# A change to a kernel

A Trainium2 kernel in raw Bass. Each change is traced through the code before it is run; then its result is given, and at the end why.

## The inputs

From the reference program:

~~~python
D_MODEL = 1024
BATCH = 1
SEQ = 256
DEPTH = 2
N_MIXERS = 2
N_A_LAYERS = (DEPTH + 1) // 2
N_B_LAYERS = DEPTH // 2
N_HEADS = 16
HEAD_DIM = 64
N_KV_HEADS = 4
GROUP = N_HEADS // N_KV_HEADS
IDX_HEADS = 8
IDX_DIM = 64
TOPK_MAX = 256
Q_BLOCK = 128
Q_W = N_HEADS * HEAD_DIM
KV_W = N_KV_HEADS * HEAD_DIM
IQ_W = IDX_HEADS * IDX_DIM
DSA_WIDTHS = (Q_W, KV_W, KV_W, IQ_W, IDX_DIM, IDX_HEADS)
DSA_IN = sum(DSA_WIDTHS)
DSA_SPLITS = tuple(int(s) for s in np.cumsum(DSA_WIDTHS)[:-1])
RWKV_HEAD = 64
RWKV_HEADS = D_MODEL // RWKV_HEAD
DECAY_LORA = 64
AAA_LORA = 64
GATE_LORA = 160
GN_EPS = 64e-5
D_FF = 2816
N_MOD = 9
RMS_EPS = 1e-6
kernel_name = "hybrid_dsa_rwkv7_macaron_adaln"
~~~

The reference program's inputs, by name, type and shape:

~~~text
x: float32 [1, 256, 1024]
c: float32 [1, 1024]
ada_w: float32 [2, 1024, 9216]
ada_b: float32 [2, 9216]
ffn_w_gu: float32 [2, 2, 1024, 5632]
ffn_w_down: float32 [2, 2, 2816, 1024]
dsa_w_in: float32 [1, 1024, 2120]
dsa_q_norm: float32 [1, 64]
dsa_k_norm: float32 [1, 64]
dsa_ik_norm: float32 [1, 64]
dsa_w_out: float32 [1, 1024, 1024]
rwkv_mu: float32 [1, 6, 1024]
rwkv_w_rkv: float32 [1, 3, 1024, 1024]
rwkv_w0: float32 [1, 1024]
rwkv_w1: float32 [1, 1024, 64]
rwkv_w2: float32 [1, 64, 1024]
rwkv_a0: float32 [1, 1024]
rwkv_a1: float32 [1, 1024, 64]
rwkv_a2: float32 [1, 64, 1024]
rwkv_g1: float32 [1, 1024, 160]
rwkv_g2: float32 [1, 160, 1024]
rwkv_k_k: float32 [1, 1024]
rwkv_k_a: float32 [1, 1024]
rwkv_r_k: float32 [1, 16, 64]
rwkv_ln_w: float32 [1, 1024]
rwkv_ln_b: float32 [1, 1024]
rwkv_w_out: float32 [1, 1024, 1024]
~~~

## The kernel

This version passes the check below. Parts that the changes do not touch are left out, as marked.

~~~python
import itertools
from contextlib import ExitStack
import concourse.bass as bass
from concourse import mybir
P = 128
F32 = mybir.dt.float32
F32R = mybir.dt.float32r
BF16 = mybir.dt.bfloat16
ALU = mybir.AluOpType
ACT = mybir.ActivationFunctionType
AX = mybir.AxisListType
RMS_EPS = 1e-6
def trunk(nc, a, out):
    SEQ, D = a["x"].shape[1:]
    TT = SEQ // P
    KD = D // P
    FF = a["ffn_w_down"].shape[2]
    FB = 256
    NB = FF // FB
    HD = 64
    QH = a["dsa_w_out"].shape[1] // HD
    KVH = 4
# ... lines 23 to 25 left out
    CH = 32
    NC = SEQ // CH
    RH = a["rwkv_r_k"].shape[1]
    WA, GL = a["rwkv_w1"].shape[2], a["rwkv_g1"].shape[2]
# ... lines 30 to 34 left out
    HALF = 512
# ... lines 36 to 40 left out
    ADA_FRONT = 4
# ... lines 42 to 48 left out
    with ctx:
# ... lines 50 to 52 left out
        def sem(name):
            return ctx.enter_context(nc.semaphore(name))
        top = {"at": -(-nc.sbuf_base // 64) * 64}
        def place(name, shape, dt=F32, at=None):
            size = 1
            for n in shape[1:]:
                size *= n
            size *= 2 if dt == BF16 else 4
            start = top["at"] if at is None else at
            t = nc.alloc_sbuf_tensor_at(name, shape, dt, offset=start)
            if at is None:
                top["at"] = -(-(start + size) // 32) * 32
            return t
# ... lines 66 to 71 left out
        mods = place("mods", [P, HV, HALF])
        h = place("h", [P, TT, D])
# ... lines 74 to 80 stand in the diff
        stat = place("stat", [P, 16])
        masks = place("masks", [P, 2, P])
        chunk_masks = place("chunk_masks", [P, 2, CH])
# ... lines 84 to 86 left out
        chunk_decay = place("chunk_decay", [P, KD, NC])
# ... lines 88 to 90 left out
        dn_at = top["at"]
# ... lines 92 to 97 left out
        hid = place("hid", [P, TT, FB])
# ... lines 99 to 101 left out
        xn = place("xn", [P, 2, HALF])
# ... lines 103 to 119 left out
        r0 = mods_at
        K1 = 1024
        gu_at = gu_hi_at
        gl_at = gu_hi_at + 32 * K1
        raw2_at = raw_at + 16 * K1
# ... lines 125 to 131 left out
        mix_w = place("mix_w", [P, KD, SEQ], at=gu_at + 24 * K1)
        mix_a = place("mix_a", [P, KD, SEQ], at=gl_at + 24 * K1)
        mix_g = place("mix_g", [P, KD, SEQ], at=r0)
# ... lines 135 to 142 stand in the diff
        keep = place("keep", [P, KD * SEQ], at=dn_at + 48 * K1)
        cum = place("cum", [P, KD, SEQ], at=r0 + 8 * K1)
# ... lines 145 to 151 stand in the diff
        v_tok = place("v_tok", [P, TT, D], at=r0)
        r_tok = place("r_tok", [P, TT, HALF], at=dn_at + 28 * K1)
        inv = place("inv", [P, TT, RH, CH], at=dn_at + 8 * K1)
        Aak = place("ak", [P, TT, RH, CH], at=dn_at + 12 * K1)
        inv_in = place("inv_in", [P, CH, CH], at=dn_at + 16 * K1)
        inv_out = place("inv_out", [P, CH, CH], at=dn_at + 20 * K1)
        inv_tmp = place("inv_tmp", [P, CH * CH], at=dn_at + 24 * K1)
# ... lines 159 to 170 stand in the diff
        gn_sq = place("gn_sq", [P, D], at=dn_at + 20 * K1)
        S_part = place("S_part", [P, KD, HD], at=dn_at + 24 * K1)
        S = [place("S_0", [P, KD, HD], at=r0 + 16 * K1), place("S_1", [P, KD, HD], at=r0 + 18 * K1)]
# ... lines 174 to 185 left out
        probs = [place("probs_0", [P, 4, SEQ], at=r0), place("probs_1", [P, 4, SEQ], at=r0 + 4 * K1),
                 place("probs_2", [P, 4, SEQ], at=xT_at + 12 * K1)]
# ... lines 188 to 191 left out
        bank = [ctx.enter_context(nc.psum_tensor(f"bank{i}", [P, HALF], F32)) for i in range(8)]
        acc = [[bank[0], bank[1]], [bank[2], bank[3]]]
        G = [bank[4], bank[5]]
        TB = [bank[6], bank[7]]
        consts = sem("consts")
# ... lines 197 to 266 left out
        wa_hid_ready = sem("wa_hid_ready")
# ... lines 268 to 272 left out
        rk_ready = sem("rk_ready")
        bonus_ready = sem("bonus_ready")
        bonus_out = sem("bonus_out")
        tok_out = sem("tok_out")
# ... lines 277 to 285 left out
        wt_ready = sem("wt_ready")
        wt_out = sem("wt_out")
        u_mm = sem("u_mm")
        u_ready = sem("u_ready")
        s_mm = sem("s_mm")
        s_ready = sem("s_ready")
        ys_ready = sem("ys_ready")
        g_out = sem("g_out")
        pairs_mm = sem("pairs_mm")
        pairs_out = sem("pairs_out")
        turned = sem("turned")
# ... lines 297 to 301 left out
        proj_out = sem("proj_out")
# ... lines 303 to 308 left out
        m_hi = sem("m_hi")
# ... lines 310 to 315 stand in the diff
        ffn_gu = a["ffn_w_gu"].rearrange("l j (k p) (g c) -> l j p k g c", p=P, g=2)
# ... lines 317 to 319 left out
        DSA_IN = [(2048, DSA_SMALL, lambda t: z_small[:, t, :]), (3 * HALF, HALF, lambda t: z[:, t, 3 * HALF:4 * HALF]),
# ... lines 321 to 323 left out
        GROUPS = [(2, "ik", None, 0), (0, "iq", 0, 0), (1, "iq", 1, 0), (0, "q", 0, 0), (1, "q", 1, 0), (7, "k", 0, 0),
# ... lines 325 to 354 left out
            return x.rearrange("p (j e c) -> p j e c", e=2, c=HD)[:, :, e, :]
# ... lines 356 to 364 stand in the diff
            return x.rearrange("p (j o e c) -> p j o e c", o=2, e=2, c=HD)[:, :, o, e, :]
        def dram_block(i, t, c):
            rows = slice((4 * t + c) * RH, (4 * t + c + 1) * RH)
# ... lines 368 to 372 left out
        def _(sp):
            x = a["x"].rearrange("b (t p) d -> p (b t) d", p=P)
            sp.dma_start(ccol[:], a["c"].rearrange("b (k p) -> p (b k)", p=P)).then_inc(c_in, 16)
            sp.wait_ge(consts, 1)
# ... lines 377 to 472 left out
            def ffn(f):
# ... lines 474 to 493 left out
                    sp.wait_ge(d_done[1], f * NB)
# ... lines 495 to 500 stand in the diff
                sp.wait_ge(ada_step, (36 - ADA_FRONT) * KD)
                sp.wait_ge(d_done[1], 3 * NB)
                for name, dst in (("rwkv_w1", w1), ("rwkv_a1", a1)):
                    sp.dma_start(dst[:], a[name][0].rearrange("(k p) n -> p k n", p=P)).then_inc(lora1_in, 16)
# ... lines 505 to 509 left out
                sp.dma_start(kk_row[:], a["rwkv_k_k"].broadcast_to([P, D])).then_inc(ln_in, 16)
# ... lines 511 to 519 left out
                sp.wait_ge(mix_split, 6)
# ... lines 521 to 526 stand in the diff
                for c in range(4):
# ... lines 528 to 533 stand in the diff
            ffn(1)
# ... lines 535 to 544 left out
        @block.gpsimd
# ... lines 546 to 556 stand in the diff
                    pool.wait_ge(made, counts[t])
# ... lines 558 to 585 left out
        def _(pe):
# ... lines 587 to 597 left out
            def front_total(j):
                pe.wait_ge(front_step, sum(KD - n for n in ON_PE[:j + 1]))
                nc.tensor.matmul(TB[j % 2][:], ones[:], front_acc[j % 2], start=False, stop=True).then_inc(ada_sum, 1)
            def ffn_total(f, b):
# ... lines 602 to 604 left out
                nc.tensor.matmul(TB[0][:], ones_r[:], acc_lo[:], start=False, stop=True).then_inc(ada_sum, 1)
            def turn_x(q, parts=range(4)):
                for i in parts:
# ... lines 608 to 614 stand in the diff
                nc.tensor.matmul(out_ap, sta_hi, mov_lo, start=False, stop=False, skip_group_check=True)
                return nc.tensor.matmul(out_ap, sta_lo, mov_hi, start=False, stop=stop, skip_group_check=True)
            def turn_tile(q, t):
# ... lines 618 to 624 stand in the diff
                for k in ks:
# ... lines 626 to 631 left out
                if ks[-1] == KD - 1:
                    mm.then_inc(g_ready[half if g is None else g], 1)
# ... lines 634 to 663 left out
            def turn_hidden(ub, half, first=False):
                pe.wait_ge(hid_ready[half], ub + 1)
# ... lines 666 to 672 stand in the diff
                if half == 0:
# ... lines 674 to 746 left out
            def dsa(q):
# ... lines 748 to 755 left out
                def turn_group(g):
# ... lines 757 to 765 left out
                    else:
                        block = IQ if what == "iq" else (Q1 if first else Q0)
                        pe.wait_ge(z_out[t], block + 1)
                        c0 = 3 * HALF if what == "iq" else 0
                        tiles = [z[:, t, c0 + (first + j) * P:c0 + (first + j + 1) * P] for j in range(4)]
# ... lines 771 to 777 stand in the diff
                    keys = (t + 1) * P
# ... lines 779 to 781 left out
                    for j in range(len(even)):
                        for b, hh in ((be, even[j]), (bo, odd[j])):
                            rows = slice(hh % 2 * HD, hh % 2 * HD + HD)
# ... lines 785 to 800 left out
                def turn_probs(j):
                    for e in range(2):
                        pe.wait_ge(probs_ready, 4 * j + 2 * e + 2)
                        if j:
                            pe.wait_ge(probsT_ready, 2 * j - 1 + e)
# ... lines 806 to 812 stand in the diff
                    if j >= 2:
# ... lines 814 to 819 left out
                    for e in range(2):
                        nc.tensor.matmul(outs[e][:, P:SEQ], z[:, 1, v0:v0 + HD], probsT[:, j % 2, e, SEQ:SEQ + P],
                                         start=False, stop=True, skip_group_check=True).then_inc(o_ready, 1)
# ... lines 823 to 854 left out
            def rwkv(q):
# ... lines 856 to 896 left out
                def some(stream, n):
                    for _ in range(n):
                        next(stream, None)
                def turn_k(d):
                    into = ((bank[0], bank[1]), (bank[2], bank[3])) if d == 0 else ((TB[0], TB[1]), (bank[2], bank[3]))
                    pe.wait_ge(proj_out, 2 * d + 2)
                    pe.wait_ge(kk_normed, 2 * d + 2)
                    for dst, src in zip(into, (kk_toks[d], k_toks[d])):
# ... lines 905 to 911 stand in the diff
                    pe.wait_ge(ab_ready, d + 1)
                    for j in range(4):
                        for n in range(NC):
                            for e in range(2):
# ... lines 916 to 922 stand in the diff
                def ak():
                    pe.wait_ge(ba_out, 2)
                    pe.wait_ge(kd_ready, 2)
                    for j in range(KD):
                        for n in range(NC):
                            for e in range(2):
# ... lines 929 to 935 stand in the diff
                                yield mm
                def by_chunk(sta, mov, into, es=range(2), first=True):
                    for j in range(KD):
                        for e in es:
                            for cc in range(4):
                                rows = chunk_of(cc)
                                mm = nc.tensor.matmul(into[e][rows, j * HD:(j + 1) * HD], sta(rows, 2 * j + e),
                                                      mov(rows, 2 * j + e), start=first and j == 0, stop=True,
                                                      skip_group_check=True, tile_position=(cc * CH, cc * CH))
                            yield j, e, mm
                def x1(t, into):
                    pe.wait_ge(pairs_out, 2)
                    pe.wait_ge(proj_out, 8)
# ... lines 949 to 952 left out
                def turn_r(d):
                    into = G if d == 0 else bank[2:4]
                    pe.wait_ge(proj_out, 10 + 2 * d)
# ... lines 956 to 962 stand in the diff
                pe.wait_ge(wa_hid_ready, 1)
# ... lines 964 to 967 left out
                pe.wait_ge(wa_hid_ready, 2)
# ... lines 969 to 972 left out
                pe.wait_ge(proj_out, 2)
# ... lines 974 to 982 left out
                pe.wait_ge(wa_hid_ready, 4)
# ... lines 984 to 993 left out
                pe.wait_ge(proj_out, 6)
# ... lines 995 to 997 left out
                x1(0, TB)
# ... lines 999 to 1015 stand in the diff
                project(R_BLOCK + 1, 1, bank[2:4])
# ... lines 1017 to 1019 left out
                turn_tok(4)
# ... lines 1021 to 1041 stand in the diff
                        ds = slice(d * HALF, (d + 1) * HALF)
                        pe.wait_ge(tok_out, 9 + 2 * t + d)
                        for rows, a in ((slice(0, P), 0), (slice(0, GL - P), 1)):
                            for o in range(2):
                                mm = nc.tensor.matmul(by_parity(ring[2 * t + d][:], o), hid_g[rows, a, t, turned_by(o)],
                                                      by_parity(g2[rows, a, ds], o), start=not a and not o, stop=a == 1,
# ... lines 1048 to 1070 stand in the diff
                pe.wait_ge(rk_ready, 1)
                for t in range(TT):
# ... lines 1073 to 1081 left out
                def wt(t, into):
                    for j in range(KD):
                        for cc, dst in into:
                            rows = chunk_of(cc)
                            for e in range(2):
                                hh = 2 * j + e
                                mm = nc.tensor.matmul(dst[half_of(e), j * CH:(j + 1) * CH], a_tok[rows, t, hs(hh)],
                                                      inv[rows, t, hh, :], start=True, stop=True,
                                                      tile_position=(cc * CH, e * HD))
                            if j == KD - 1:
                                mm.then_inc(wt_ready, 1)
                u0(0)
                pe.wait_ge(pairs_out, 6)
                pe.wait_ge(bonus_out, 1)
                wt(0, list(enumerate(bank[2:4] + TB)))
# ... lines 1097 to 1140 stand in the diff
            pe.wait_ge(consts, 6)
            pe.wait_ge(c_ready, 3)
# ... lines 1143 to 1152 left out
        def _(act):
            def round_acc(v):
                act.wait_ge(ada_step, (v - ADA_FRONT) * KD + KD)
                nc.scalar.copy(acc_hi[:], ada_acc[:]).then_inc(acc_hi_ready, 1)
# ... lines 1157 to 1328 left out
            def rwkv(q):
# ... lines 1330 to 1341 left out
                def round_mix(m, halves=range(2)):
                    for half in halves:
# ... lines 1344 to 1350 left out
                        nc.scalar.copy(xT_hi[:, ks, :], mixes[m][:, ks, :]).then_inc(mix_hi_ready, 1)
                def projected(n, banks, dst):
                    for t in range(TT):
                        act.wait_ge(g_ready[t], n + 1)
                        nc.scalar.copy(dst(t), banks[t][:]).then_inc(proj_out, 1)
                def values_out(n, banks, d):
                    for t in range(TT):
# ... lines 1358 to 1372 stand in the diff
                        nc.scalar.activation(dst[:, m, :], bank[m // 2][:, m % 2 * SEQ:(m % 2 + 1) * SEQ],
# ... lines 1374 to 1442 left out
                x1_to_U(0, TB)
# ... lines 1444 to 1454 stand in the diff
                projected(R_BLOCK + 1, bank[2:4], lambda t: r_tok[:, t, :])
# ... lines 1456 to 1459 left out
                for t in range(TT):
                    for d in range(2):
                        act.wait_ge(g_ready_rwkv, 2 * t + d + 1)
                        nc.scalar.copy(g_tok[:, t, d * HALF:(d + 1) * HALF], ring[2 * t + d][:]).then_inc(g_out, 1)
# ... lines 1464 to 1466 left out
                nc.scalar.copy(rstat[:, 0:2 * RH], TB[0][:, 0:2 * RH]).then_inc(bonus_out, 1)
# ... lines 1468 to 1472 left out
                def m_out(i, src):
                    t, d = divmod(i, 2)
                    act.wait_ge(turned, 24 + i + 1)
# ... lines 1476 to 1485 left out
                u0s = [bank[0:2], TB]
                for c in range(NC):
# ... lines 1488 to 1496 stand in the diff
                            wt_out_of(at, src)
                    if c == 3:
                        round_block(RWKV_OUT0 + 1, 0, free=True, halves=range(0, 1))
                    elif c == 4:
                        act.wait_ge(ys_ready, 1)
# ... lines 1502 to 1602 left out
        def _(dve):
            count = {"step": 0, "root": 0}
            def chain(ins):
                count["step"] += 1
                ins.then_inc(dve_step, 1)
                dve.wait_ge(dve_step, count["step"])
# ... lines 1609 to 1741 left out
            def rwkv(q):
# ... lines 1743 to 1755 left out
                def mix_in(i, dst, each=False):
                    for k in range(KD):
                        ins = nc.vector.scalar_tensor_tensor(out=dst[:, k, :], in0=xxT[:, k, :], scalar=mu[:, i, k:k + 1],
                                                             in1=uT[:, k, :], op0=ALU.mult, op1=ALU.add)
                        if each or k == KD - 1:
                            ins.then_inc(mix_ready, 1)
                def rest_of_mix(m, halves=range(2)):
                    for half in halves:
                        ks = slice(4 * half, 4 * half + 4)
# ... lines 1765 to 1767 left out
                def part_of(x, d, t):
# ... lines 1769 to 1774 stand in the diff
                        nc.vector.tensor_tensor(kk_toks[d][:, t, :], k_toks[d][:, t, :], kk_row[:, d * HALF:(d + 1) * HALF],
# ... lines 1776 to 1785 left out
                def ab(d):
                    for t in range(TT):
                        src = (bank[t], TB[t])[d]
# ... lines 1789 to 1800 stand in the diff
                def ba_masked(d):
                    for e in range(2):
                        src = (bank[e], TB[e])[d]
                        dve.wait_ge(ba_ready, 2 * d + e + 1)
                        for t in range(TT):
                            dst = inv[:, t, :, :].rearrange("p (d j e) c -> p d j e c", d=2, e=2)[:, d, :, e, :]
                            ins = nc.vector.tensor_tensor(dst, src[:, t * P:(t + 1) * P].rearrange("p (j c) -> p j c", c=CH),
                                                          mask_of(0, 4), ALU.mult)
                        ins.then_inc(ba_out, 1)
                def ak_masked():
                    for e in range(2):
                        dve.wait_ge(pairs_mm, e + 1)
                        dst = Aak[:].rearrange("p t (j e) c -> p (t j) e c", e=2)[:, :, e, :]
                        nc.vector.tensor_tensor(dst, bank[e][:].rearrange("p (j c) -> p j c", c=CH), mask_of(0, 16), ALU.mult
                                                ).then_inc(pairs_out, 1)
                def rp_masked(t):
# ... lines 1817 to 1826 stand in the diff
                        src = (G, bank[2:4])[d][t]
                        dve.wait_ge(turned, 8 + 6 * d + t + 1)
                        ins = nc.vector.tensor_tensor(part_of(rT, d, t), four(src), part_of(decay_in, d, t), ALU.mult)
                    ins.then_inc(r_ready, 1)
# ... lines 1831 to 1835 left out
                for e in range(2):
# ... lines 1837 to 1843 stand in the diff
                nc.vector.tensor_tensor_scan(cum[:].rearrange("p k c -> p (k c)"), keep[:],
                                             sigT[:].rearrange("p k c -> p (k c)"), 0.0, ALU.mult, ALU.add
# ... lines 1846 to 1852 left out
                dve.wait_ge(ln_in, 16)
# ... lines 1854 to 1866 stand in the diff
                    ins = nc.vector.tensor_scalar(gain[:, k, :], aT[:, k, :], cols[:, 3, k:k + 1], cols[:, 5, k:k + 1],
                                                  ALU.mult, ALU.add)
# ... lines 1869 to 1893 left out
                for s_ in range(CH - 2, -1, -1):
# ... lines 1895 to 1901 left out
                    else:
                        ins.then_inc(inv_made, 1)
# ... lines 1904 to 1915 left out
                    elif n == 25:
# ... lines 1917 to 1923 stand in the diff
                    return rstat[:, n + t * RH:n + (t + 1) * RH]
# ... lines 1925 to 1965 left out
                def rest_quarter(i, k0):
# ... lines 1967 to 1973 left out
                    if k0:
                        ins.then_inc(split[i], 1)
# ... lines 1976 to 1982 left out
                for c in range(NC):
# ... lines 1984 to 1992 stand in the diff
                    elif c == 1:
# ... lines 1994 to 2002 left out
                    if c < NC - 1:
                        dve.wait_ge(s_mm, c + 1)
# ... lines 2005 to 2292 left out
~~~

## The check

Each version is built for the chip and then run in the instruction-level simulator with its race detector on. The run must end, and the outputs must be finite and agree with the reference within bounds. A version can fail by a data race, a semaphore race, a deadlock, NaN or inf, wrong values, a read of memory that it has not written, or a refusal by the build. The simulator fills memory that was never written with NaN and refuses most reads of bytes that still belong to an earlier tile. The race detector takes semaphore waits and drains, with what follows from them, as order. Queue order serves between TensorE's matmuls and transposes, except in the row-tile case below; on another engine it does not order a compute instruction's write after an earlier compute instruction's read, whatever the distance. It also counts as data races, when nothing orders them, two engines on one PSUM bank and 32-partition quadrant, reads included; two matmuls from different row tiles of one tiling mode into one bank and quadrant; and two Pool instructions in which different Q7 cores both read or both write the same 16 partitions, the cores being counted from each operand's start partition. A wait on an engine's compute instruction covers its earlier compute instructions. Most reads of SBUF or PSUM bytes last written under another tensor's name are refused, padding included.

## Change 1, to the kernel above

~~~diff
--- before.py
+++ after.py
@@ -74,7 +74,7 @@
         xT_at = top["at"]
         xT_hi = place("xT_hi", [P, KD, SEQ], F32R)
         xT_lo = place("xT_lo", [P, KD, SEQ], F32R)
-        ident = place("ident", [P, P + 64])
+        ident = place("ident", [P, P + 2 * CH])
         ones = place("ones", [P, P])
         ccol = place("ccol", [P, KD])
         cact = place("cact", [P, KD])
@@ -135,8 +135,8 @@
         mix_v = place("mix_v", [P, KD, SEQ], at=gu_at + 24 * K1)
         mix_r = place("mix_r", [P, KD, SEQ], at=gl_at + 24 * K1)
         mixes = [mix_k, mix_v, mix_r]
-        hid_wa = place("hid_wa", [P, TT, P + HD], at=r0 + 16 * K1)
-        hid_g = place("hid_g", [P, 2, TT, P + HD], at=r0 + 16 * K1)
+        hid_wa = place("hid_wa", [P, TT, P + CH], at=r0 + 16 * K1)
+        hid_g = place("hid_g", [P, 2, TT, P + CH], at=r0 + 16 * K1)
         kk_junk = place("kk_junk", [P, 8, HD], BF16, at=r0 + 19 * K1)
         sigT = place("sigT", [P, KD, SEQ], at=dn_at + 32 * K1)
         aT = place("aT", [P, KD, SEQ], at=dn_at + 40 * K1)
@@ -145,7 +145,7 @@
         decay_in = place("decay_in", [P, KD, SEQ], at=dn_at + 48 * K1)
         gain = place("gain", [P, KD, SEQ], at=dn_at)
         decay_before, negT = sigT, sigT
-        bT, kdT, rT = aT, gain, decay_in
+        rT = decay_in
         k_toks = [place("k_tok_0", [P, TT, HALF], at=dn_at + 20 * K1), place("k_tok_1", [P, TT, HALF], at=r0)]
         kk_toks = [place("kk_tok_0", [P, TT, HALF], at=dn_at + 24 * K1), place("kk_tok_1", [P, TT, HALF], at=r0 + 4 * K1)]
         kk_row = place("kk_row", [P, D], at=dn_at + 28 * K1)
@@ -159,12 +159,13 @@
         U = place("U", [P, TT, D], at=raw2_at)
         g2 = place("g2", [P, 2, D], at=gl_at + 24 * K1)
         a_tok = place("a_tok", [P, TT, D], at=gu_at)
-        b_tok = place("b_tok", [P, TT, D], at=dn_at + 32 * K1)
-        kd_tok = place("kd_tok", [P, TT, D], at=xT_at)
-        rp = [place("rp_0", [P, RH, 2, CH], at=dn_at + 28 * K1), place("rp_1", [P, RH, 2, CH], at=dn_at + 12 * K1)]
+        kd_b = [place("kd_b_0", [P, 4, NC, 2, CH], at=r0 + 8 * K1), place("kd_b_1", [P, 4, NC, 2, CH], at=gu_at + 24 * K1)]
+        kdb_tok = place("kdb_tok", [P, 2 * TT, D], at=xT_at)
+        vU = [place("vU_0", [P, 2, D], at=dn_at + 32 * K1), place("vU_1", [P, 2, D], at=raw2_at)]
+        rp = [place("rp_0", [P, 2, RH, CH], at=dn_at + 28 * K1), place("rp_1", [P, 2, RH, CH], at=dn_at + 12 * K1)]
         rk = place("rk", [P, KD, SEQ], at=gl_at)
-        g_tok = place("g_tok", [P, TT, D], at=r0 + 8 * K1)
-        WT = place("WT", [P, KD, SEQ], at=dn_at + 40 * K1)
+        g_tok = place("g_tok", [P, TT, D], at=dn_at + 40 * K1)
+        WT = place("WT", [P, KD, SEQ], at=r0 + 8 * K1)
         ln = place("ln", [P, 2, D], at=dn_at + 16 * K1)
         late = place("late", [P, TT, D], at=dn_at)
         y_tok = [place("y_tok_0", [P, D], at=dn_at + 8 * K1), place("y_tok_1", [P, D], at=dn_at + 16 * K1)]
@@ -310,6 +311,8 @@
         m_split = sem("m_split")
         ln_in = sem("ln_in")
         zeroed = sem("zeroed")
+        v_placed = [sem("v_placed_0"), sem("v_placed_1")]
+        y_from_state = sem("y_from_state")
         masks_made = sem("masks_made")
         gn_step = sem("gn_step")
         m_ready = [m_ready_0, m_ready_1]
@@ -356,9 +359,12 @@
         def chunk_rows(c):
             return slice(c * CH, (c + 1) * CH)
         def place_of(j, cc):
-            return (cc + 2 * (j % 2)) % 4
+            return (cc - j % 2) % 4
         def turned_by(j):
-            return slice(j % 2 * HD, j % 2 * HD + P)
+            return slice(j % 2 * CH, j % 2 * CH + P)
+        def ident_turned(j, back=False):
+            c0 = CH + (-1 if back else 1) * (j % 2) * CH
+            return ident[:, c0:c0 + P]
         def by_parity(x, o):
             return x.rearrange("p (j o c) -> p j o c", o=2, c=P)[:, :, o, :]
         def by_head_pair(x, e, o):
@@ -495,6 +501,10 @@
                 sp.dma_start(last_raw[:], ffn_dn[layer, j, :, 2 * NB - 2:2 * NB, :]).then_inc(last_in, 16)
             def rwkv(q):
                 w_r, w_k, w_v = (a["rwkv_w_rkv"][0, i] for i in range(3))
+                def values_placed(t):
+                    for at in range(4):
+                        r0 = at % 2 * HD
+                        sp.dma_start(vU[t][r0:r0 + CH, at // 2, :], v_tok[chunk_rows(at), t, :]).then_inc(v_placed[t], 16)
                 load_projection(K_BLOCK, w_k, 1)
                 slot_free(3 * (NB - 1), 2, False)
                 sp.dma_start(g1[:], a["rwkv_g1"][0].rearrange("(k p) n -> p k n", p=P)).then_inc(lora1_in, 16)
@@ -521,6 +531,9 @@
                 sp.dma_start(g2[:, 0, :], a["rwkv_g2"][0, 0:P, :]).then_inc(lora1_in, 16)
                 sp.dma_start(g2[0:GL - P, 1, :], a["rwkv_g2"][0, P:GL, :]).then_inc(lora1_in, 16)
                 load_projection(RWKV_OUT0, a["rwkv_w_out"][0], 0)
+                sp.wait_ge(proj_out, 8)
+                sp.wait_ge(turned, 14)
+                values_placed(0)
                 sp.wait_ge(inv_made, 1)
                 sp.dma_start(inv_dram[1], inv_out[:].rearrange("p s u -> p (s u)")).then_inc(inv_stored, 16)
                 sp.wait_ge(inv_stored, 16)
@@ -528,6 +541,8 @@
                     sp.dma_start(sbuf_block(0, c), dram_block(1, 0, c)).then_inc(inv_back[0], 16)
                 for i, name in enumerate(("rwkv_ln_w", "rwkv_ln_b")):
                     sp.dma_start(ln[:, i, :], a[name].broadcast_to([P, D])).then_inc(ln_in, 16)
+                sp.wait_ge(wt_ready, 5)
+                values_placed(1)
                 load_projection(RWKV_OUT0, a["rwkv_w_out"][0], 1)
             ffn(0)
             dsa()
@@ -546,11 +561,11 @@
         def _(pool):
             nc.gpsimd.memset(front_bias[:], 0.0).then_inc(consts, 1)
             nc.gpsimd.memset(stat[:, 8:9], RMS_EPS).then_inc(consts, 1)
-            nc.gpsimd.memset(ident[:, 0:P], 0.0).then_inc(consts, 1)
+            nc.gpsimd.memset(ident[:, CH:CH + P], 0.0).then_inc(consts, 1)
             nc.gpsimd.memset(ones[:], 1.0).then_inc(consts, 1)
             nc.gpsimd.memset(ada_bias[:], 0.0).then_inc(consts, 1)
             pool.wait_ge(consts, 5)
-            nc.gpsimd.affine_select(out=ident[:, 0:P], in_=ident[:, 0:P], compare_op=ALU.not_equal, fill=1.0, base=0,
+            nc.gpsimd.affine_select(out=ident[:, CH:CH + P], in_=ident[:, CH:CH + P], compare_op=ALU.not_equal, fill=1.0, base=0,
                                     pattern=[[-1, P]], channel_multiplier=1).then_inc(consts, 1)
             def causal(made, counts, buf, fill, masked):
                 for t in range(TT):
@@ -608,7 +623,7 @@
                     pe.wait_ge(xn_ready, 4 * q + i + 1)
                     for k in range(4):
                         mm = nc.tensor.transpose(bank[4 + i][:, k * P:(k + 1) * P], xn[:, i % 2, k * P:(k + 1) * P],
-                                                 ident[:, 0:P])
+                                                 ident[:, CH:CH + P])
                     mm.then_inc(xn_turned, 1)
             def products(out_ap, sta_hi, sta_lo, mov_hi, mov_lo, start, stop):
                 nc.tensor.matmul(out_ap, sta_hi, mov_hi, start=start, stop=False, skip_group_check=True)
@@ -618,7 +633,7 @@
                 for d in range(2):
                     pe.wait_ge(xn_ready, 4 * q + 2 * t + d + 1)
                     for k in range(4):
-                        mm = nc.tensor.transpose(bank[2 * t + d][:, k * P:(k + 1) * P], xn[:, d, k * P:(k + 1) * P], ident[:, 0:P])
+                        mm = nc.tensor.transpose(bank[2 * t + d][:, k * P:(k + 1) * P], xn[:, d, k * P:(k + 1) * P], ident[:, CH:CH + P])
                     mm.then_inc(xn_turned, 1)
             def gate_up(n, par, half, width=HALF, ks=range(KD), g=None, split_k=None):
                 tok = slice(half * P, (half + 1) * P)
@@ -666,7 +681,7 @@
                 if not first:
                     pe.wait_ge(hT_ready[half], ub)
                 for t in range(2):
-                    mm = nc.tensor.transpose(TB[half][:, t * P:(t + 1) * P], hid[:, half, t * P:(t + 1) * P], ident[:, 0:P])
+                    mm = nc.tensor.transpose(TB[half][:, t * P:(t + 1) * P], hid[:, half, t * P:(t + 1) * P], ident[:, CH:CH + P])
                 mm.then_inc(t_ready[half], 1)
             def down_last(f, half):
                 pe.wait_ge(hT_ready[half], f * NB + NB)
@@ -771,7 +786,7 @@
                         if what == "q":
                             pe.wait_ge(relu_ready, {0: 3, 1: 4, 2: 6, 3: 5}[b])
                     for j, tile in enumerate(tiles):
-                        mm = nc.tensor.transpose(bank[b][:, j * P:(j + 1) * P], tile, ident[:, 0:P])
+                        mm = nc.tensor.transpose(bank[b][:, j * P:(j + 1) * P], tile, ident[:, CH:CH + P])
                     mm.then_inc(group_turned, 1)
                 def score_pair(i):
                     (be, t, even), (bo, _, odd) = SCORES[i], SCORES[i + 1]
@@ -806,7 +821,7 @@
                         for t in range(TT):
                             for k in range(t + 1):
                                 mm = nc.tensor.transpose(bank[4 + e][:, (t + k) * P:(t + k + 1) * P],
-                                                         probs[j % 3][:, 2 * e + t, k * P:(k + 1) * P], ident[:, 0:P])
+                                                         probs[j % 3][:, 2 * e + t, k * P:(k + 1) * P], ident[:, CH:CH + P])
                         mm.then_inc(probs_turned, 1)
                 def attend(j):
                     pe.wait_ge(probsT_ready, 2 * j + 2)
@@ -905,7 +920,7 @@
                         for t in range(TT):
                             for j in range(4):
                                 mm = nc.tensor.transpose(dst[t][:, j * P:(j + 1) * P], src[:, t, j * P:(j + 1) * P],
-                                                         ident[:, turned_by(j)])
+                                                         ident_turned(j))
                             mm.then_inc(turned, 1)
                 def ba(d):
                     into = (bank[0], bank[1]) if d == 0 else TB
@@ -916,7 +931,7 @@
                                 part = (half_of(e), 4 * d + j, chunk_of(n))
                                 t, cc = divmod(n, 4)
                                 mm = nc.tensor.matmul(into[e][chunk_of(cc), (4 * t + j) * CH:(4 * t + j + 1) * CH],
-                                                      bT[part], negT[part], start=True, stop=True,
+                                                      kd_b[d][half_of(e), j, n, 1, :], negT[part], start=True, stop=True,
                                                       tile_position=(e * HD, cc * CH))
                                 if j == 3 and n == NC - 1:
                                     mm.then_inc(ba_ready, 1)
@@ -929,7 +944,8 @@
                                 part = (half_of(e), j, chunk_of(n))
                                 t, cc = divmod(n, 4)
                                 mm = nc.tensor.matmul(bank[e][chunk_of(cc), (8 * t + j) * CH:(8 * t + j + 1) * CH],
-                                                      kdT[part], negT[part], start=True, stop=True,
+                                                      kd_b[j // 4][half_of(e), j % 4, n, 0, :], negT[part],
+                                                      start=True, stop=True,
                                                       tile_position=(e * HD, cc * CH))
                                 if j == KD - 1 and n == NC - 1:
                                     mm.then_inc(pairs_mm, 1)
@@ -956,7 +972,7 @@
                     for t in range(TT):
                         for j in range(4):
                             mm = nc.tensor.transpose(into[t][:, j * P:(j + 1) * P], r_tok[:, t, j * P:(j + 1) * P],
-                                                     ident[:, turned_by(j)])
+                                                     ident_turned(j))
                         mm.then_inc(turned, 1)
                 lora_in(0)
                 pe.wait_ge(lora2_in, 2 * 16)
@@ -999,17 +1015,21 @@
                 project(R_BLOCK + 1, 0, bank[2:4])
                 x1(1, bank[0:2])
                 turn_r(0)
-                srcs = [negT, kdT, bT]
                 ring = TB + bank[0:2]
+                two_of = lambda r: slice(r * HD, (r + 1) * HD)
                 def turn_tok(i):
-                    what, t, d = i // 4, i // 2 % 2, i % 2
+                    t, d = i // 2 % 2, i % 2
                     if i >= 4:
                         pe.wait_ge(tok_out, i - 3)
                     else:
                         pe.wait_ge(x1_out, i + 1)
                     for j in range(4):
-                        mm = nc.tensor.transpose(ring[i % 4][:, j * P:(j + 1) * P],
-                                                 srcs[what][:, 4 * d + j, t * P:(t + 1) * P], ident[:, 0:P])
+                        if i < 4:
+                            src = negT[:, 4 * d + j, t * P:(t + 1) * P]
+                        else:
+                            n0 = (i - 4) // 2 * 2
+                            src = kd_b[d][:, j, n0:n0 + 2].rearrange("p n w c -> p (n w c)")
+                        mm = nc.tensor.transpose(ring[i % 4][:, j * P:(j + 1) * P], src, ident[:, CH:CH + P])
                     mm.then_inc(turned, 1)
                 turn_tok(0)
                 turn_tok(1)
@@ -1021,21 +1041,21 @@
                 turn_tok(5)
                 def pairs(t, into):
                     for j in range(KD):
-                        for cc in range(4):
-                            for i, sta in enumerate((bT, kdT)):
-                                for e in range(2):
-                                    part = (half_of(e), j, chunk_of(4 * t + cc))
-                                    mm = nc.tensor.matmul(into[e][chunk_of(cc), (2 * j + i) * CH:(2 * j + i + 1) * CH],
-                                                          sta[part], rT[part], start=True, stop=True,
-                                                          tile_position=(e * HD, cc * CH))
-                                    if j == KD - 1 and cc == 3 and i:
-                                        mm.then_inc(pairs_mm, 1)
-                                    yield mm
+                        for at in range(4):
+                            for e in range(2):
+                                n0 = (at // 2 * KD + j) * CH
+                                both = kd_b[j // 4][half_of(e), j % 4, 4 * t + at].rearrange("p w c -> p (w c)")
+                                mm = nc.tensor.matmul(into[e][two_of(at % 2), n0:n0 + CH], both,
+                                                      rT[half_of(e), j, chunk_of(4 * t + at)], start=True, stop=True,
+                                                      tile_position=(e * HD, at % 2 * HD))
+                                if j == KD - 1 and at == 3:
+                                    mm.then_inc(pairs_mm, 1)
+                                yield mm
                 pe.wait_ge(r_ready, 2)
                 pairs_stream = itertools.chain(pairs(0, G), pairs(1, bank[2:4]))
                 for i in range(6, 12):
                     turn_tok(i)
-                    some(pairs_stream, 16)
+                    some(pairs_stream, 8)
                 pe.wait_ge(lora1_in, 5 * 16)
                 for t in range(TT):
                     for d in range(2):
@@ -1048,23 +1068,29 @@
                                                       skip_group_check=True)
                             if a:
                                 mm.then_inc(g_ready_rwkv, 1)
-                            some(pairs_stream, 20)
+                            some(pairs_stream, 10)
                 in_turn = [(e, 2 * jj + (a + e) % 2) for a in range(2) for jj in range(KD // 2) for e in range(2)]
-                def state_update(c, sta, values, first):
+                def state_update(c):
                     t, cc = divmod(c, 4)
                     for e, j in in_turn:
-                        at = place_of(j, cc)
+                        a, r = divmod(place_of(j, cc), 2)
                         c0 = j // 2 * HD
                         mm = nc.tensor.matmul(bank[2 + j % 2][e * HD:(e + 1) * HD, c0:c0 + HD],
-                                              sta[chunk_of(at), t, hs(2 * j + e)], values[chunk_of(at), t, hs(2 * j + e)],
-                                              start=first and j < 2, stop=not first, skip_group_check=True,
-                                              tile_position=(at * CH, e * HD))
-                    return mm
-                def outputs(t, what, values, into, es=range(2), first=False):
-                    for _, _, mm in by_chunk(lambda rows, hh: rp[t][rows, hh, what, :],
-                                             lambda rows, hh: values[rows, t, hs(hh)], into, es, first):
-                        pass
-                    return mm
+                                              kdb_tok[two_of(r), 2 * t + a, hs(2 * j + e)],
+                                              vU[t][two_of(r), a, hs(2 * j + e)],
+                                              start=j < 2, stop=True, skip_group_check=True,
+                                              tile_position=(r * HD, e * HD))
+                    mm.then_inc(s_mm, 1)
+                def outputs(t):
+                    for j in range(KD):
+                        for e in range(2):
+                            for at in range(4):
+                                a, r = divmod(at, 2)
+                                mm = nc.tensor.matmul(ys[t][e][chunk_of(at), j * HD:(j + 1) * HD],
+                                                      rp[t][two_of(r), a, 2 * j + e, :], vU[t][two_of(r), a, hs(2 * j + e)],
+                                                      start=False, stop=True, skip_group_check=True,
+                                                      tile_position=(r * HD, at * CH))
+                    mm.then_inc(ys_ready, 1)
                 ys = [G, [bank[1], bank[0]]]
                 u0s = [bank[0:2], TB]
                 pe.wait_ge(g_out, 4)
@@ -1097,44 +1123,48 @@
                 pe.wait_ge(wt_out, 4)
                 u0(1)
                 wt(1, list(enumerate(bank[2:4] + G)))
+                begun = set()
                 for c in range(NC):
                     t, cc = divmod(c, 4)
                     def with_state(into, sta, done=None):
                         for i, (e, j) in enumerate(in_turn):
                             at = place_of(j, cc)
+                            first = done is None and (t, e, at) not in begun
+                            if first:
+                                begun.add((t, e, at))
                             mm = nc.tensor.matmul(into[e][chunk_of(at), j * HD:(j + 1) * HD],
                                                   sta[half_of(e), j, chunk_of(4 * t + at)], S[c % 2][half_of(e), j, :],
-                                                  start=False, stop=True, skip_group_check=True,
+                                                  start=first, stop=True, skip_group_check=True,
                                                   tile_position=(e * HD, at * CH))
                             if done is not None and i >= RH - 2:
                                 mm.then_inc(done, 1)
+                        return mm
                     if c:
                         pe.wait_ge(s_ready, c)
                         with_state(u0s[t], WT, u_mm)
+                    if c == 1:
+                        pe.wait_ge(wt_out, 8)
+                    if c:
+                        with_state(ys[t], rT).then_inc(y_from_state, 1)
                     if c == 0:
                         pe.wait_ge(wt_out, 6)
-                    if c < NC - 1:
-                        state_update(c, kd_tok, v_tok, True)
+                    if cc == 0:
+                        pe.wait_ge(v_placed[t], 4 * 16)
                     pe.wait_ge(u_ready, 2 * c + 2)
                     if c < NC - 1:
-                        state_update(c, b_tok, U, False).then_inc(s_mm, 1)
-                    if c:
-                        with_state(ys[t], rT)
-                    if c == 0:
-                        pe.wait_ge(wt_out, 8)
-                        outputs(0, 1, v_tok, ys[0], first=True)
-                    elif c == 3:
-                        outputs(1, 1, v_tok, ys[1], first=True)
-                    elif c == 4:
-                        outputs(0, 0, U, ys[0]).then_inc(ys_ready, 1)
-                outputs(1, 0, U, ys[1]).then_inc(ys_ready, 1)
+                        state_update(c)
+                    if c == 4:
+                        pe.wait_ge(y_from_state, 3)
+                        outputs(0)
+                pe.wait_ge(y_from_state, NC - 1)
+                outputs(1)
                 def turn_y(t, into):
                     for d in range(2):
                         pe.wait_ge(m_ready[t], d + 1)
                         for k in range(4):
                             mm = nc.tensor.transpose(into[d][:, k * P:(k + 1) * P],
                                                      y_tok[t][:, (4 * d + k) * P:(4 * d + k + 1) * P],
-                                                     ident[:, turned_by(k)])
+                                                     ident_turned(k, True))
                         mm.then_inc(turned, 1)
                 turn_y(0, G)
                 mixer_out(q, RWKV_OUT0, 1, m_split, lambda: turn_y(1, bank[1:3]))
@@ -1358,15 +1388,15 @@
                         dst = v_tok[:, t, d * HALF:(d + 1) * HALF]
                         act.wait_ge(g_ready[t], n + 1)
                         nc.scalar.copy(by_parity(dst, 0), by_parity(banks[t][:], 0))
-                        for g in range(2):
-                            to, src = slice(g * HD, (g + 1) * HD), slice((1 - g) * HD, (2 - g) * HD)
-                            ins = nc.scalar.copy(by_parity(dst, 1)[to], by_parity(banks[t][:], 1)[src])
+                        for at in range(4):
+                            ins = nc.scalar.copy(by_parity(dst, 1)[chunk_rows(at)],
+                                                 by_parity(banks[t][:], 1)[chunk_rows((at + 1) % 4)])
                         ins.then_inc(proj_out, 1)
                 def lora_hidden(i, dst, src, fn):
                     act.wait_ge(lora_ready, i + 1)
                     by_tile = src.rearrange("p (t c) -> p t c", t=TT)
                     nc.scalar.activation(dst[:, :, 0:P], by_tile, fn)
-                    nc.scalar.activation(dst[:, :, P:P + HD], by_tile[:, :, 0:HD], fn).then_inc(wa_hid_ready, 1)
+                    nc.scalar.activation(dst[:, :, P:P + CH], by_tile[:, :, 0:CH], fn).then_inc(wa_hid_ready, 1)
                 def lora_sigmoid(e, dst):
                     for m in range(KD):
                         act.wait_ge(wa_ready, 4 * e + m // 2 + 1)
@@ -1444,11 +1474,11 @@
                 round_half(R_BLOCK + 1, 1)
                 x1_to_U(1, bank[0:2])
                 ring = TB + bank[0:2]
-                dsts = [a_tok, kd_tok, b_tok]
                 def tok(i, after):
-                    what, t, d = i // 4, i // 2 % 2, i % 2
+                    t, d = i // 2 % 2, i % 2
+                    dst = a_tok[:, t] if i < 4 else kdb_tok[:, (i - 4) // 2]
                     act.wait_ge(turned, after + i + 1)
-                    nc.scalar.copy(dsts[what][:, t, d * HALF:(d + 1) * HALF], ring[i % 4][:]).then_inc(tok_out, 1)
+                    nc.scalar.copy(dst[:, d * HALF:(d + 1) * HALF], ring[i % 4][:]).then_inc(tok_out, 1)
                 act.wait_ge(turned, 10)
                 tok(0, 10)
                 tok(1, 10)
@@ -1488,9 +1518,10 @@
                     t, cc = divmod(c, 4)
                     act.wait_ge(u_mm, 2 * c + 2)
                     for o in range(2):
-                        rows = chunk_rows(place_of(o, cc))
-                        ins = nc.scalar.copy(by_head_pair(U[rows, t, :], 1, o),
-                                             u0s[t][1][rows, :].rearrange("p (j o c) -> p j o c", o=2, c=HD)[:, :, o, :])
+                        at = place_of(o, cc)
+                        a0 = at % 2 * HD + CH
+                        ins = nc.scalar.copy(by_head_pair(vU[t][a0:a0 + CH, at // 2, :], 1, o),
+                                             u0s[t][1][chunk_rows(at), :].rearrange("p (j o c) -> p j o c", o=2, c=HD)[:, :, o, :])
                     ins.then_inc(u_ready, 1)
                     if c == 0:
                         for at, src in enumerate(bank[2:4] + TB + bank[2:4] + G):
@@ -1769,6 +1800,8 @@
                     return x[:, 4 * d:4 * d + 4, t * P:(t + 1) * P]
                 def four(b):
                     return b[:].rearrange("p (k c) -> p k c", k=4)
+                def chunks(x):
+                    return x.rearrange("p k (n c) -> p k n c", c=CH)
                 def kk_scaled(d):
                     for t in range(TT):
                         dve.wait_ge(proj_out, 2 * d + t + 1)
@@ -1789,12 +1822,14 @@
                         dve.wait_ge(turned, 4 * d + t + 1)
                         nc.vector.scalar_tensor_tensor(out=part_of(negT, d, t), in0=four(src), scalar=-1.0,
                                                        in1=part_of(decay_before, d, t), op0=ALU.mult, op1=ALU.mult)
-                        ins = nc.vector.tensor_tensor(part_of(bT, d, t), four(src), part_of(aT, d, t), ALU.mult)
+                        ins = nc.vector.tensor_tensor(kd_b[d][:, :, 4 * t:4 * t + 4, 1, :], chunks(four(src)), chunks(part_of(aT, d, t)),
+                                                      ALU.mult)
                     ins.then_inc(ab_ready, 1)
                 def kd(d):
                     for t in range(TT):
                         dve.wait_ge(turned, 4 * d + t + 3)
-                        ins = nc.vector.tensor_tensor(part_of(kdT, d, t), four(bank[2 + t]), part_of(gain, d, t), ALU.mult)
+                        ins = nc.vector.tensor_tensor(kd_b[d][:, :, 4 * t:4 * t + 4, 0, :], chunks(four(bank[2 + t])),
+                                                      chunks(part_of(gain, d, t)), ALU.mult)
                     ins.then_inc(kd_ready, 1)
                 def mask_of(i, n):
                     return chunk_masks[:, i:i + 1, :].broadcast_to([P, n, CH])
@@ -1817,10 +1852,8 @@
                     for e in range(2):
                         src = (G, bank[2:4])[t][e]
                         dve.wait_ge(pairs_mm, 2 + 2 * t + e + 1)
-                        dst = rp[t][:].rearrange("p (j e) a c -> p j e (a c)", e=2)[:, :, e, :]
-                        mask = chunk_masks[:, 1:2, :].unsqueeze(1).broadcast_to([P, 8, 2, CH])
-                        nc.vector.tensor_tensor(dst.rearrange("p j (a c) -> p j a c", a=2),
-                                                src[:].rearrange("p (j a c) -> p j a c", a=2, c=CH), mask, ALU.mult
+                        dst = rp[t][:].rearrange("p a (j e) c -> p (a j) e c", e=2)[:, :, e, :]
+                        nc.vector.tensor_tensor(dst, src[:].rearrange("p (j c) -> p j c", c=CH), mask_of(1, 16), ALU.mult
                                                 ).then_inc(pairs_out, 1)
                 def r_scaled(d):
                     for t in range(TT):
@@ -1837,7 +1870,8 @@
                     rows = slice(e * HD, (e + 1) * HD)
                     nc.vector.tensor_copy(rk_heads[rows, :, e], cols[rows, 4, :]).then_inc(zeroed, 1)
                 chain(nc.vector.tensor_scalar(cols[:, 5, :], cols[:, 3, :], -1.0, 1.0, ALU.mult, ALU.add))
-                chain(nc.vector.tensor_copy(ident[:, P:P + HD], ident[:, 0:HD]))
+                chain(nc.vector.tensor_copy(ident[:, 0:CH], ident[:, P:P + CH]))
+                chain(nc.vector.tensor_copy(ident[:, P + CH:P + 2 * CH], ident[:, CH:2 * CH]))
                 rest_half(K_BLOCK + 1, 0)
                 dve.wait_ge(wa_out, KD)
                 dve.wait_ge(zeroed, 5)
@@ -1854,13 +1888,12 @@
                 kk_scaled(0)
                 mix_in(0, mix_r)
                 dve.wait_ge(decay_out, 1)
-                ends = lambda o: decay_in[:].rearrange("p (k o) (t g u c) -> p k o t g u c", o=2, t=TT, g=2, u=2
-                                                       )[:, :, o, :, :, :, CH - 1]
-                into = lambda o: chunk_decay[:].rearrange("p (k o) (t g u) -> p k o t g u", o=2, t=TT, g=2)[:, :, o]
+                ends = lambda o: decay_in[:].rearrange("p (k o) (n c) -> p k o n c", o=2, c=CH)[:, :, o, :, CH - 1]
+                into = lambda o: chunk_decay[:].rearrange("p (k o) n -> p k o n", o=2)[:, :, o]
+                nc.vector.tensor_copy(into(0), ends(0))
                 for t in range(TT):
-                    nc.vector.tensor_copy(into(0)[:, :, t], ends(0)[:, :, t])
-                    for g in range(2):
-                        nc.vector.tensor_copy(into(1)[:, :, t, g], ends(1)[:, :, t, 1 - g])
+                    nc.vector.tensor_copy(into(1)[:, :, 4 * t + 1:4 * t + 4], ends(1)[:, :, 4 * t:4 * t + 3])
+                    nc.vector.tensor_copy(into(1)[:, :, 4 * t:4 * t + 1], ends(1)[:, :, 4 * t + 3:4 * t + 4])
                 dve.wait_ge(wa_out, 2 * KD)
                 dve.wait_ge(mix_ready, KD + 5)
                 for k in range(KD):
@@ -1917,7 +1950,10 @@
                         r_scaled(1)
                 dve.wait_ge(r_ready, 2)
                 rp_masked(0)
-                nc.vector.tensor_tensor(rk[:], rT[:], kdT[:], ALU.mult).then_inc(rk_ready, 1)
+                for d in range(2):
+                    ks = slice(4 * d, 4 * d + 4)
+                    ins = nc.vector.tensor_tensor(chunks(rk[:, ks, :]), chunks(rT[:, ks, :]), kd_b[d][:, :, :, 0, :], ALU.mult)
+                ins.then_inc(rk_ready, 1)
                 rp_masked(1)
                 rest_of_block(RWKV_OUT0, 1, halves=range(0, 1))
                 def rstat_of(n, t):
@@ -1984,9 +2020,10 @@
                     t, cc = divmod(c, 4)
                     dve.wait_ge(u_mm, 2 * c + 1)
                     for o in range(2):
-                        rows = chunk_rows(place_of(o, cc))
-                        ins = nc.vector.tensor_copy(by_head_pair(U[rows, t, :], 0, o),
-                                                    u0s[t][0][rows, :].rearrange("p (j o c) -> p j o c", o=2, c=HD)[:, :, o, :])
+                        at = place_of(o, cc)
+                        a0 = at % 2 * HD + CH
+                        ins = nc.vector.tensor_copy(by_head_pair(vU[t][a0:a0 + CH, at // 2, :], 0, o),
+                                             u0s[t][0][chunk_rows(at), :].rearrange("p (j o c) -> p j o c", o=2, c=HD)[:, :, o, :])
                     ins.then_inc(u_ready, 1)
                     if c == 0:
                         late_shift(0)
~~~

### Trace

1. Hunks in order.
- `ident` is 192 wide, with the identity at columns 32:160. `hid_wa` and `hid_g` have P+32 columns. `bT` and `kdT` go.
- `kd_b_0` (r0+8K) and `kd_b_1` (gu_at+24K) are 8 KiB each. `kdb_tok` is 16 KiB at xT_at. `vU_0` is at dn+32K, `vU_1` at raw2_at. `rp` is re-laid; `g_tok` goes to dn+40K and `WT` to r0+8K.
- New semaphores: `v_placed`, `y_from_state`. `place_of`, `turned_by` and `ident_turned` now rotate by 32.
- SP: two `values_placed` calls. Pool: identity moved. PE: transposes, ba, ak, `turn_tok`, pairs, state update, outputs and loop.
- ACT: `values_out`, `lora_hidden`, `tok`, the U copy. DVE: ab, kd, `rp_masked`, ident copies, `chunk_decay`, rk, the U copy.

2. Does the rotation agree everywhere? `values_out` puts source chunk `(at + 1) % 4` into slot at, so an odd block holds chunk cc in slot cc-1; `(cc - j % 2) % 4` says the same. `ident_turned(1)` is columns 64:192: identity columns 32..127, then the copy `ident[:, P + CH:P + 2 * CH]` of columns 32:64, which are identity 0..31. Slot 0 gets chunk 1, in agreement. With back, columns 0:128 begin with the copy of 128:160, identity 96..127, so output chunk 0 takes slot 3, which holds chunk 0. `turned_by(1)` is 32:160, covered by the extra 32 columns.

3. `chunk_decay`: odd slot s holds chunk s+1. `into(1)[4t+1:4t+4]` takes `ends(1)[4t:4t+3]`, and chunk 4t takes slot 4t+3. That matches.

4. Are the ident copies made before they are read? Both are in `chain`, ahead of `kk_scaled(0)` on DVE, and `turn_k` waits `kk_normed`. The transposes that take `ident[:, CH:CH + P]` use 32:160, which Pool writes and the chain only reads.

5. Rows for the merged product. `turn_tok(4)` flattens `kd_b[d][:, j, 0:2]` as (n w c): kd of chunk 0 on rows 0..31, b on 32..63, chunk 1 on 64..127. `values_placed` puts v at rows `at % 2 * HD`, block at//2; U goes to `at % 2 * HD + CH`. Middle trip i=8: n0=4, `kdb_tok` index 2, which is 2·1+0. Last, i=11: n0=6, index 3. The contraction pairs kd with v and b with U over 64 rows.

6. Pairs: 8·4·2 = 64 yields per t, 128 in all; `some` takes 6·8 + 8·10 = 128. Output columns `(at // 2 * KD + j) * CH` end at 512. `pairs_mm` still gains two per t. `rp_masked` writes (a j) with strides 512 and 64, which merge evenly; rows follow kd/b of 32 each, and `chunk_masks` was already applied per 32-row quadrant. Each e writes its own bank, so row tiles do not meet.

7. State update and row tiles. For (bank 2 + j%2, e half), the first j in `in_turn` is 0 or 1: (e0,j0), (e1,j1), later (e0,j1), (e1,j0). `start=j < 2` therefore hits each bank-half first. At cc=0 even j has r=0, odd j has place 3, r=1: one row tile per bank. The next c swaps them, but `pe.wait_ge(s_ready, c)` lies between.

8. Do `ys` accumulate properly without an initial product? At c=1, even j writes quadrant 1 and odd j quadrant 0, each with `start=first`; c=2 begins quadrant 2, c=3 quadrant 3. All four bank-quadrants are cleared by c=3. Columns never written (even j in 0, odd j in 3) have clear bits, so `outputs(0)` with `start=False` overwrites them; the others add. This is the Trainium skill's PSUM rule: the first flag clears bank by quadrant, then clear bits overwrite.

9. Do row tiles e and r collide in `ys`? `with_state` uses row tile e, `outputs` uses r=at%2. `pe.wait_ge(y_from_state, 3)` covers c=1..3 before `outputs(0)`; NC-1 = 7 covers all before `outputs(1)`. Within `outputs`, quadrant at always has row tile at%2. G was written by `wt(1, ...)`; `wt_out` 8 is awaited at c=1 before the first `ys` write. Banks 1 and 0 for t=1: `s_ready` 4 at c=4 follows state update 3, which waited `u_ready` 8, so both readers have finished.

10. `vU_0` over negT. SP waits `turned` 14: `turn_k` gives 8, `turn_r(0)` 10, `turn_tok(0..3)` 14, since DVE expects `turn_r(1)` at 15 and 16. The last negT reads are those transposes, with ba and ak earlier on PE. `proj_out` 8 covers four k and four v evacuations. The wait stands before `inv_made`, but `turned` 14 rests on x1 and both R blocks, whose last split comes inside the inverse loop, not on `inv_made` at its end, so no cycle is visible.

11. `vU_1` over `U`. `wt(0)` gives four increments, so `wt_ready` 5 comes from `wt(1)`, after `u0(1)` on PE. The Trainium skill says matmuls complete in program order, so U's reads are done. Four DMAs raise `v_placed[t]`, and the wait is the full 64.

12. `kdb_tok` covers xT_hi and xT_lo. `turn_tok(4)` stands after `project(R_BLOCK + 1, 1, ...)`, so ACT's write after that `turned` value follows the projection reads. Later reuse as y halves follows `turn_y`, behind the whole loop.

13. `WT` over `kd_b_0`: PE reads (pairs, `turn_tok`) precede `wt`; DVE's rk read is awaited by `rk_ready` 1 before `wt`. `g_tok` over aT: the g products follow `r_ready` 2, behind ab on DVE.

14. `kd_b_0` over cum, and `kd_b_1` over mix_v: the first needs every cum reader finished. ab reads `decay_before`, so its producer must precede; the exact lines are left out. The mix_v split's place relative to `ab(1)` is left out too, so neither supports a finding.

15. Operands: ab's patterns have three free dimensions (k, n, c), within the 3-D tensor-tensor layout. The U copy starts at partitions 32 or 96, with one input. `S[(c+1)%2]` is rewritten only after `s_mm`, and `with_state(ys, rT)` now stands before that update, so its reads are covered.

16. Every visible index, count and ordering closes. The riskiest new access is `outputs` after `with_state` in the same bank and quadrant from another row tile, closed by `pe.wait_ge(y_from_state, 3)` and the NC-1 wait. The unseen reuse of cum and mix_v leaves some risk of a data race. The forecast is a pass.

Verdict before the run: it passes the check (chance of passing: 77 in 100).

### Result

The version passed the check. It also gave the right result on a Trainium2 chip.

## Why change 1 passed

A near version failed with a data race:

~~~text
PsumBankConflict: PSUM bank conflict (core 0): PE WRITE(bank1) and the earlier PE WRITE(bank1) both use PSUM bank 1, partitions 96-127, and nothing orders them: the earlier instruction is PE instruction #4785 and engine PE is only synchronized with PE instructions through #4778. PSUM collision: two Tensor Engine matmuls from different row tiles (stationary operands at SBUF partitions 0 and 64, tiling mode 64x32) write the same PSUM bank quadrant (partitions 96-127 and 96-127) without ordering. The PE array runs different row tiles of one tiling mode concurrently; on trn2 this is NRT error 1004 (PSUM_COLLISION) at 4 or more fp32 columns per matmul and silently wrong sums at 1-2 columns.
[cut]
~~~

From that version to this one:

~~~diff
--- before.py
+++ after.py
@@ -313,4 +313,5 @@
         zeroed = sem("zeroed")
         v_placed = [sem("v_placed_0"), sem("v_placed_1")]
+        y_from_state = sem("y_from_state")
         masks_made = sem("masks_made")
         gn_step = sem("gn_step")
@@ -1138,4 +1139,5 @@
                             if done is not None and i >= RH - 2:
                                 mm.then_inc(done, 1)
+                        return mm
                     if c:
                         pe.wait_ge(s_ready, c)
@@ -1144,5 +1146,5 @@
                         pe.wait_ge(wt_out, 8)
                     if c:
-                        with_state(ys[t], rT)
+                        with_state(ys[t], rT).then_inc(y_from_state, 1)
                     if c == 0:
                         pe.wait_ge(wt_out, 6)
@@ -1153,5 +1155,7 @@
                         state_update(c)
                     if c == 4:
+                        pe.wait_ge(y_from_state, 3)
                         outputs(0)
+                pe.wait_ge(y_from_state, NC - 1)
                 outputs(1)
                 def turn_y(t, into):
~~~

The easiest break is two row tiles writing one bank and quadrant of `ys`. `with_state` places head half e on row tile e, while `outputs` uses `r` of `divmod(at, 2)`. With e=0 and at=3, these are stationary partitions 0 and 64 writing partitions 96-127.

`ys[1][0]` is `bank[1]`, the bank in the near version's message. The pair is likely `with_state(ys[1], rT)` at c=7, where even j goes to place 3, against `outputs(1)` at at=3. The last matmul into that quadrant with e=0 is j=6, seventh in `in_turn`. If the last `u_mm` matmul is #4778, that is #4785, as printed. At c=7 the following `u_ready` wait covers only the earlier U matmuls.

The added `.then_inc(y_from_state, 1)` runs for c=1 to 7, so `pe.wait_ge(y_from_state, NC - 1)` waits for all seven before `outputs(1)`.

`outputs(0)` was already ordered: `pe.wait_ge(s_ready, c)` at c=4 follows `s_mm` 4 from `state_update(3)`, which is issued after c=3's `with_state(ys[t], rT)`.

The rule, stated by the check, the message and the PSUM page, is that different row tiles of one tiling mode may not write one bank and quadrant unordered.

The trace in hindsight. Step 9 decided it: it named row tile e against r=at%2 and closed it with the `y_from_state` waits; the near run confirms the `NC - 1` half. Recounted: 64 + 64 pair yields against 48 + 80 taken, `turned` 14, `wt_ready` 5 inside `wt(1)`, and seven `y_from_state` increments.

Step 9 did not see that the wait for 3 repeats an order that `s_ready` 4 already gives.

Step 14 rested on left-out lines about `cum` and `mix_v`; the pass settles that doubt for the simulator, and the chip run gave the right result. Step 12's remark on later reuse as y halves also rests on lines not printed.

To carry over. When a change makes matmuls from different row tiles of one tiling mode accumulate into one PSUM bank and quadrant, check each handover for a completion wait or an explicit drain that covers the last earlier matmul, above all on the final loop trip, where no next trip's wait follows to cover it.
